# A change to a kernel

A Trainium2 kernel in raw Bass. Each change is traced through the code before it is run; then its result is given, and at the end why.

## The inputs

From the reference program:

~~~python
D_MODEL = 1024
BATCH = 1
SEQ = 1024
DEPTH = 1
MIX_WIDTH = D_MODEL
RWKV_WIDTH = MIX_WIDTH // 2
RWKV_HEAD_DIM = 64
RWKV_HEADS = RWKV_WIDTH // RWKV_HEAD_DIM
RWKV_DECAY_LORA = 64
RWKV_AAA_LORA = 64
RWKV_GATE_LORA = 128
RWKV_GN_EPS = 64e-5
GLA_WIDTH = MIX_WIDTH - RWKV_WIDTH
GLA_HEADS = 4
GLA_DV = GLA_WIDTH // GLA_HEADS
GLA_DK = GLA_DV // 2
GLA_KEY_WIDTH = GLA_HEADS * GLA_DK
GLA_GATE_LORA = 16
GLA_GATE_TEMP = 16.0
GLA_CHUNK = 64
CONV_WIDTH = 3
PLE_DIM = 256
D_FF = -(-8 * D_MODEL // (3 * 256)) * 256
NORM_EPS = 1e-6
RWKV_SPLITS = (RWKV_WIDTH, 2 * RWKV_WIDTH, 3 * RWKV_WIDTH,
               3 * RWKV_WIDTH + 2 * RWKV_DECAY_LORA,
               3 * RWKV_WIDTH + 2 * RWKV_DECAY_LORA + RWKV_AAA_LORA)
RWKV_IN_WIDTH = RWKV_SPLITS[-1] + RWKV_GATE_LORA
GLA_SPLITS = (2 * GLA_KEY_WIDTH + GLA_WIDTH, 2 * GLA_KEY_WIDTH + 2 * GLA_WIDTH)
GLA_IN_WIDTH = GLA_SPLITS[-1] + 2 * GLA_GATE_LORA
IN_WIDTH = RWKV_IN_WIDTH + GLA_IN_WIDTH
GRID_W = 64
def setup_inputs(seed=0):
    out = dict(first_inputs(seed))
    for name, value in second_inputs(seed + 1).items():
        if name != "x":
            out[name + "_2"] = value
    return out
def setup_inputs(seed=0):
    import zlib
    import numpy as np
    out = dict(_drawn_inputs(seed))
    spreads = {}
    factors = {'rwkv_ln_b': 5.857,
     'gla_a_up': 3.0,
     'ple_gate_b': 8.0,
     'ctx_2': 6.264,
     'c_ctx_2': 3.003,
     'b_ada_2': 3.407,
     'norm1_g_2': 8.0,
     'norm2_g_2': 22.074,
     'dw_bias_2': 36.919,
     'conv_ln_g_2': 51.803,
     'conv_ln_b_2': 47.371,
     'rpb_2': 25.1,
     'final_g_2': 21.769}
    for name, (base, spread) in spreads.items():
        noise = np.random.default_rng([zlib.crc32(name.encode()), seed]).standard_normal(out[name].shape)
        drawn = base * np.exp(spread * noise) if base else spread * noise
        out[name] = __import__('jax').numpy.asarray(drawn.astype(out[name].dtype))
    for name, factor in factors.items():
        out[name] = (out[name] * factor).astype(out[name].dtype)
    return out
~~~

## The kernel

This version passes the check below. Parts that the changes do not touch are left out, as marked.

~~~python
import math
from contextlib import ExitStack
import numpy as np
import concourse.bass as bass
from concourse import mybir
F32 = mybir.dt.float32
F32R = mybir.dt.float32r
ALU = mybir.AluOpType
ACTF = mybir.ActivationFunctionType
AX = mybir.AxisListType
PART = 128
TOK = 1024
# ... lines 13 to 21 left out
NSUB = 16
# ... lines 23 to 37 left out
def constants():
# ... lines 39 to 66 left out
    c["gram_mask"] = np.tile(m.reshape(CH, -1), (2, 1))
# ... lines 68 to 76 left out
    c["eye16"] = np.tile(np.eye(16, dtype=f).reshape(1, 1, 256), (32, 2, 1)).reshape(32, 512)
# ... lines 78 to 99 left out
    def one(self, *name):
        self.n += 1
        if name:
            self.at[name] = self.n
        return self.sem, self.step
# ... lines 105 to 113 left out
class Engine(Count):
    def __init__(self, nc, name, eng):
        super().__init__(nc, name, 1)
        self.queue, self.e, self.seen = eng, Mute(), {}
    def wait_ge(self, *marks):
        for counter, n in marks:
            if counter.real and n > self.seen.get(counter, 0):
                self.seen[counter] = n
                self.e.wait_ge(counter.sem, n * counter.step)
# ... lines 123 to 132 left out
def rep(ap, n):
    return ap.unsqueeze(1).to_broadcast([ap.shape[0], n] + list(ap.shape[1:]))
def rep_mid(ap, n):
    return ap.unsqueeze(2).to_broadcast([ap.shape[0], ap.shape[1], n, ap.shape[2]])
def rep_last(ap, n):
    return ap.to_broadcast([ap.shape[0], ap.shape[1], n])
H01 = [slice(0, 64), slice(64, 128)]
class Columns:
    def __init__(self):
        self.rows, self.at, self.n = [], {}, 0
    def add(self, name, ap2d):
        self.at[name] = self.n
        r = 0
        while r < ap2d.shape[0]:
            k = min(ap2d.shape[0] - r, PART - self.n % PART)
            self.rows.append((self.n, k, ap2d[r:r + k, :]))
            self.n += k
            r += k
class Kernel:
    def __init__(self, nc, ins, out):
        self.nc, self.i, self.out = nc, ins, out
        self.counters = []
        self.pe = self.engine("pe", nc.tensor)
        self.act = self.engine("act", nc.scalar)
        self.dve = self.engine("dve", nc.vector)
        self.pool = self.engine("pool", nc.gpsimd)
        self.sp = self.engine("sp", nc.sync)
        self.engines = (self.pe, self.act, self.dve, self.pool, self.sp)
        self.t_misc, self.t_h, self.t_st, self.t_in = (self.transfer(n) for n in ("t_misc", "t_h", "t_st", "t_in"))
        self.t_n, self.t_z, self.t_keep = (self.transfer(n) for n in ("t_n", "t_z", "t_keep"))
        self.t_k, self.t_r = ([self.transfer(f"{n}{k}") for k in range(8)] for n in ("t_k", "t_r"))
        self.t_b = [self.transfer(f"t_b{k}") for k in range(4)]
        self.t_lat = [self.transfer(f"t_lat{k}") for k in range(2)]
        self.t_zb, self.t_nb = self.transfer("t_zb"), self.transfer("t_nb")
        self.t_x = [self.transfer(f"t_x{k}") for k in range(3)]
        self.t_a = [self.transfer(f"t_a{k}") for k in range(4)]
        self.t_w = [self.transfer(f"t_w{n}") for n in range(2)]
        self.t_d = [self.transfer(f"t_d{n}") for n in range(2)]
        self.t_out = [self.transfer(f"t_out{n}") for n in range(2)]
        self.ps = nc.alloc_psum_tensor("ps", [PART, 8, HALF], F32)
        self.room, self.made, self.also = 0, 0, {}
        self.dram = {}
        for n, shape in (("h", (NBLK, PART, D)), ("rows", (4, D)), ("la", (NBLK, PART, 512)), ("sg", (2, NBLK + 1, PART, RW)), ("lo", (3, PART, TOK)),
                         ("nd", (2, LANES, PART, CH)), ("zd", (2, 8, 4, 2, 2, 16, 16)), ("v", (PART, 4, TOK)), ("y_gla", (PART, 4, TOK)),
                         ("rpb", (HEADS, RPB_R, GRID, PART))):
            self.dram[n] = nc.dram_tensor(f"{n}_dram", shape, F32, kind="Internal").ap()
    def engine(self, name, queue):
        e = Engine(self.nc, name, queue)
        self.counters.append(e)
        return e
    def transfer(self, name):
        t = Count(self.nc, name, 16)
        self.counters.append(t)
        return t
    def sb(self, name, shape, dt=F32):
        n = 4
        for s in shape[1:]:
            n *= s
        self.made += 1
        t = self.nc.alloc_sbuf_tensor_at(f"{name}_{self.made}", shape, dt, offset=self.base + self.room)
        self.room += -(-n // 32) * 32
        assert self.base + self.room <= self.nc.sbuf_usable_end, (name, self.room)
        return t
    def meet(self, me, name, *more):
# ... lines 197 to 221 left out
        i, sb = self.i, self.sb
# ... lines 223 to 250 left out
    def plan_block1(self):
        sb = self.sb
# ... lines 253 to 294 left out
        self.room = r6
        self.gsum_raw = sb("gsum_raw", [PART, 2 * GSLOT * CH])
        self.room = r2 + 4 * 4 * TOK
        self.g_E = [sb("g_E", [PART, 4, GSLOT, CH]) for k in range(2)]
        self.room = r3 + 75 * TOK + TOK // 2
        self.g_o = sb("g_o", [PART, 4, TOK])
        self.room = r3 + 17 * TOK * 4 + 256
        self.rp = sb("b_rp", [HEADS * RPB_R, PART])
        self.room = r3 + 64 * TOK - 4 * TOK
        self.g_tmp = sb("g_tmp", [PART, 2, TOK])
        self.room = r2
        self.rkv = sb("r_rkv", [PART, 12, TOK])
        r4 = self.room
        put = self.put
        self.rw = [[put(112 + 4 * k, "rwr", [PART, D]) for k in range(3)], [put(124 + 4 * k, "rwh", [PART, D], F32R) for k in range(2)],
                   [put(112 + 4 * k, "rwl", [PART, D], F32R) for k in range(3)]]
        self.r_zp = [put(132 + 4.03125 * k, "r_zp", [PART, TOK + 2]) for k in range(2)]
        self.r_sh = [put(140.0625, "r_sh", [PART, TOK]), put(196, "r_sh", [PART, TOK])]
        self.r_alo, self.r_aup = put(144.0625, "r_alo", [CH, TOK]), put(148.0625, "r_aup", [CH, RW])
        self.r_hsel, self.r_omka, self.eye = put(151, "r_hsel", [PART, 2]), put(151.0625, "r_omka", [PART, 4]), put(150.5, "eye", [PART, CH])
        self.bb, self.kk = put(152, "r_bb", [PART, 4, TOK]), put(168, "r_kk", [PART, 4, TOK])
        self.r_wlo, self.r_sglo, self.r_inv = put(152, "r_wlo", [PART, TOK]), put(160, "r_sglo", [PART, TOK]), put(164, "r_inv", [PART, TOK])
        self.r_w0, self.r_sg, self.r_wup = put(96, "r_w0", [PART, 2, RW]), [put(100 + 4 * k, "r_sg", [PART, 2, RW]) for k in range(2)], put(108, "r_wup", [PART, RW])
        self.r_kw = [put(100 + 4 * k, "r_wide", [PART, TOK]) for k in range(2)]
        self.r_t = [put(at, "r_t", [PART, TOK]) for at in (96, 108, 96, 196)]
        self.mod_rows = put(148.0625, "mod_rows", [DC, 4 * PART])
        self.VT = put(96, "s_VT", [PART, NSUB, 4, CH])
        self.room = self.r0 + 112 * 1024
# ... lines 323 to 329 stand in the diff
        self.room = self.r0 + 150 * 1024 + 800
        self.F, self.last = [sb("s_F", [PART, LANES, 1]) for k in range(3)], sb("s_last", [PART, LANES, 1])
        self.room = self.r0 + 32 * 1024
        self.AR, self.MM = ([sb(n, [PART, LANES, 2, CH]) for k in range(3)] for n in ("s_AR", "s_MM"))
        self.ZZ = [sb("s_ZZ", [PART, 4, 2, 2, CH]) for k in range(2)]
        self.room = self.r0 + 184 * 1024
        self.BKT, self.ZZ2, self.Z16 = [sb("s_BKT", [PART, LANES, 2, CH]) for k in range(3)], sb("s_ZZ2", [PART, LANES, 2, CH]), sb("s_Z16", [32, 2, 2, 16, 16])
        self.room = self.r0 + 16 * 1024
        self.NM, self.BK = [sb("s_NM", [PART, LANES, 2, CH]) for k in range(3)], sb("s_BK", [PART, LANES, 2, CH])
        self.r_sglo2, self.r_gup, self.r_hones = put(116, "r_sglo", [PART, TOK]), put(120, "r_gup", [PART, RW]), put(122, "r_hones", [PART, PART])
        self.r_hsel2, self.r_v = put(122.5, "r_hsel", [PART, 2]), put(168, "r_v", [PART, 4, TOK])
        self.r_sq, self.r_wide = [put(at, "r_sq", [PART, TOK]) for at in (124, 128)], [put(at, "r_wide", [PART, TOK]) for at in (112, 136)]
    def split_ring(self, name):
        return [[self.sb(name + part, [PART, D], F32 if part == "r" else F32R) for k in range(2)] for part in "rhl"]
    def put(self, kb, name, shape, dt=F32):
        self.room = self.r0 + int(1024 * kb)
        return self.sb(name, shape, dt)
    def plan_tail(self):
        put, wide, rows = self.put, [PART, DC, TOK], [PART, NBLK, D]
        hf, row = [PART, DC, HALF], [PART, D]
        self.o_w, self.o_wh, self.ys = put(32, "o_w", [PART, DC, D]), put(140, "o_wh", [PART, DC, D], F32R), put(172, "ys_h", wide, F32R)
        self.o_wl, self.ys_l = put(32, "o_wl", [PART, DC, D], F32R), put(0, "ys_l", wide, F32R)
        self.H = put(64, "H", rows)
        self.hn = [(put(96, "hn_h0", hf, F32R), put(112, "hn_l0", hf, F32R)), (put(32, "hn_h1", hf, F32R), put(48, "hn_l1", hf, F32R))]
        self.n_post, self.hs, self.n_pre = put(128, "n_post", row), put(132, "hs", row), put(136, "n_pre", row)
        self.hs4 = [put(188 + 4 * t, "hs4", row) for t in range(4)]
        self.fsum, self.act_g, self.act_h = put(0, "fsum", rows), put(128, "act_g", [PART, TOK]), put(132, "act_h", [PART, TOK])
        self.f1 = self.mlp_tiles(2, uw=156, uh=140, ul=156, dw=172, dl=172, dh=180, hh=188, hl=196)
# ... lines 358 to 473 left out
        sp, w = self.sp, blocks[j]
# ... lines 475 to 480 left out
        sp, w = self.sp, blocks[j]
# ... lines 482 to 503 left out
    def split_low(self, eng, tag, ring, blocks, j):
        n = blocks[j].shape[0] // PART * blocks[j].shape[1]
        eng.wait_ge(self.act[tag, "wh", j])
        if j >= 2:
            eng.wait_ge(self.pe[tag, j - 2])
        eng.e.tensor_tensor(ring[2][j % 2][:, 0:n], ring[0][j % 2][:, 0:n], ring[1][j % 2][:, 0:n].bitcast(F32), ALU.subtract) \
            .then_inc(*eng.one(tag, "wl", j))
# ... lines 511 to 571 left out
    def setup_sp(self):
        sp = self.sp
        sp.e.dma_start(self.ident[:], self.i["k_ident"]).then_inc(*self.t_misc.one("ident"))
        sp.wait_ge(self.dve["zeroed"])
        for at, k, src in self.columns.rows:
            sp.e.dma_start(self.rows[at % PART:at % PART + k, at // PART, 0:src.shape[1]], src).then_inc(*self.t_misc.one("rows"))
        self.meet(sp, "setup")
    def setup_pe(self):
        pe = self.pe
        pe.wait_ge(self.t_misc["rows"])
# ... lines 582 to 632 left out
    def gla_in_sp(self):
        sp, i, blocks = self.sp, self.i, self.gla_blocks()
# ... lines 635 to 641 left out
        for d in range(2):
            sp.e.dma_start(self.g_aup[16 * d:16 * d + 16, 256 * d:256 * d + 256], i["gla_a_up"][0, d]).then_inc(*self.t_misc.one())
            sp.e.dma_start(self.g_ab[:, 256 * d:256 * d + 256], i["gla_a_b"][0, d:d + 1, :].to_broadcast([PART, 256])) \
                .then_inc(*self.t_misc.one("g_ab"))
# ... lines 646 to 652 left out
        sp.e.dma_start(self.dram["rpb"].rearrange("h r q c -> (h r) q c"), rep(self.rp[:], GRID)).then_inc(*self.t_h.one("rpb"))
# ... lines 654 to 656 left out
        sp.e.dma_start(self.dram["la"].rearrange("n p c -> p n c"), self.g_la[:]).then_inc(*self.t_misc.one("la"))
        self.meet(sp, "gla_in", self.t_misc["la"], self.t_h["rpb"])
    def gla_in_pe(self):
        pe, blocks = self.pe, self.gla_blocks()
        def decays(t):
            pe.wait_ge(self.dve["alo"], self.t_misc["g_ab"], self.act["x_inv"])
# ... lines 663 to 666 left out
        after = {(j, 1): (lambda t=j - 2: decays(t)) for j in range(2, 6)}
        after[0, 1] = lambda: self.over_pe("x", NBLK, self.x_w[0][:].rearrange("p a b -> p (a b)"))
# ... lines 669 to 674 left out
    def gla_in_act(self):
# ... lines 676 to 685 left out
        act.e.activation(two(self.g_inv[:]), self.ps[:, 6:8, :], ACTF.Copy).then_inc(*act.one("x_inv"))
        act.wait_ge(act["cc"])
        hs = (slice(0, NBLK // 2), slice(NBLK // 2, NBLK))
        for j in range(13):
# ... lines 690 to 698 left out
            if j == 4:
                act.c.activation(self.g_qkv[:, 0:2, :], self.g_qkv[:, 0:2, :], ACTF.Copy, scale=CH ** -0.5).then_inc(*act.one())
# ... lines 701 to 711 left out
    def gla_in_dve(self):
# ... lines 713 to 726 left out
        for j in range(13):
# ... lines 728 to 734 left out
            to = self.g_alo[:] if j == 0 else z[:, 1:TOK + 1] if j < 9 else o[:]
            dve.c.tensor_tensor(two(to), self.bank2(j, rows), two(self.g_inv[0:rows]), ALU.mult).then_inc(*dve.one("g_read", j))
# ... lines 737 to 746 left out
            for t in (2 * j - 4, 2 * j - 3) if 2 <= j < 6 else ():
                dve.wait_ge(self.pe["g_la", t], self.t_misc["g_ab"])
# ... lines 749 to 761 left out
    def gla_scan_sp(self):
        sp, i, la = self.sp, self.i, self.dram["la"]
        sp.e.dma_start(self.g_eye[:], i["k_stack_eye"]).then_inc(*self.t_misc.one())
        sp.e.dma_start(self.gsum_raw[:], i["k_gsum"]).then_inc(*self.t_misc.one())
        sp.e.dma_start(self.gmask[:].rearrange("p a c -> p (a c)"), i["k_gla_mask"]).then_inc(*self.t_misc.one("gmask"))
# ... lines 767 to 797 left out
    def gla_scan_pe(self):
# ... lines 799 to 807 left out
        pe.wait_ge(act["gsum"], act["g_VT", 3], dve["g_VT", 7], self.t_misc["gmask"])
# ... lines 809 to 862 left out
    def gla_scan_act(self):
        pe, act, dve, ps = self.pe, self.act, self.dve, self.ps
        L = [slice(0, 2), slice(2, 4)]
        self.gla_high_act(0)
        act.wait_ge(self.t_misc["gmask"])
        self.part_act(self.gsum[:].rearrange("p a c -> p (a c)"), self.gsum_raw[:], "gsum")
        for b in range(4):
            act.wait_ge(pe["g_VT", b])
            act.e.activation(self.g_VT[:, 2 * b:2 * b + 2].rearrange("p c l v -> p (c l v)"), ps[:, b, :], ACTF.Copy).then_inc(*act.one("g_VT", b))
# ... lines 872 to 879 left out
        def keys(n, d):
            act.wait_ge(pe["g_sc", n, d])
            act.e.activation(self.g_KeT[n % 2][:, L[d]], ps[:, 2 + 2 * d:4 + 2 * d, 448:512], ACTF.Copy).then_inc(*act.one("g_KeT", n, d))
        for u in range(-2, NSUB):
            n, g = u + 1, u + 2
            if 0 <= u < NSUB - 1:
                act.wait_ge(dve["g_S", u - 1])
                for l in range(4):
                    last = (CH - 1, 0)[l // 2]
                    act.e.activation(self.g_S[(u + 1) % 2][:, l, :], self.g_S[u % 2][:, l, :], ACTF.Copy,
# ... lines 890 to 896 left out
            if 0 <= u < NBLK:
                act.wait_ge(pe["g_oo", u])
                for d in range(2):
                    act.e.activation(self.gla_out_of(u, d), self.gla_made(d), ACTF.Copy).then_inc(*act.one("g_o", u))
# ... lines 901 to 909 left out
    def gla_scan_dve(self):
        pe, act, dve, ps = self.pe, self.act, self.dve, self.ps
        L = [slice(0, 2), slice(2, 4)]
# ... lines 913 to 916 left out
        dve.wait_ge(act["gsum"], self.t_misc["gmask"])
        def scores(n, d):
            SM, P = self.g_SM[d], self.g_P[n % 2][:, L[d]]
            last = (CH - 1, 0)[d]
            dve.wait_ge(act["g_KeT", n, d])
            dve.c.tensor_tensor(SM[:], ps[:, 2 + 2 * d:4 + 2 * d, 0:GLEV * CH + 1], rep(self.gmask[:, d], 2), ALU.mult).then_inc(*dve.one("g_sm", n, d))
# ... lines 923 to 927 left out
        for u in range(-2, NSUB):
# ... lines 929 to 933 left out
            for d in range(2) if g < NSUB else ():
                W, E = self.gla_tokens(g, d), self.g_E[g % 2][:, L[d]]
                dve.wait_ge(act["g_E", g, 1, d])
                dve.e.tensor_tensor(self.g_Kb[g % 2][:, L[d]], rep_mid(self.g_qkv[:, 2:4, W], GLEV + 1), E[:, :, 0:GLEV + 1], ALU.mult).then_inc(*dve.one())
                if u >= 0:
                    dve.wait_ge(pe["g_oo", u])
                dve.e.tensor_tensor(self.g_Qs[g % 2][:, L[d]], rep_mid(self.g_qkv[:, 0:2, W], GLEV + 1), E[:, :, 1:GSLOT], ALU.mult).then_inc(*dve.one("g_Qs", g, d))
            if 0 <= u < NSUB - 1:
                S = self.g_S[(u + 1) % 2][:].rearrange("p (d l) v -> p d (l v)", d=2)
# ... lines 943 to 996 left out
    def rwkv_in_sp(self):
        sp, i, blocks, sg = self.sp, self.i, self.rwkv_blocks(), self.dram["sg"]
# ... lines 999 to 1002 left out
        for dst, src in ((self.r_hsel[:], i["k_head_sel"]), (self.r_aup[:], i["rwkv_a_up"][0]), (self.eye[:], i["k_stack_eye"])):
            sp.e.dma_start(dst, src).then_inc(*self.t_misc.one())
        for d in range(2):
            sp.e.dma_start(self.r_wup[CH * d:CH * d + CH, :], i["rwkv_w_up"][0, d]).then_inc(*self.t_misc.one())
            sp.e.dma_start(self.r_w0[:, d, :], i["rwkv_w0"][0, d:d + 1, :].to_broadcast([PART, RW])).then_inc(*self.t_misc.one("r_small"))
# ... lines 1008 to 1026 left out
        for t, n in ((self.tri[:].rearrange("p a b -> p (a b)"), i["k_tri"]), (self.gram_mask[:].rearrange("p a b c -> p (a b c)"), i["k_gram_mask"]),
                     (self.lev_mask[:].rearrange("p a b c -> p (a b c)"), i["k_lev_mask"][:, 4 * 2 * CH:])):
            sp.e.dma_start(t, n).then_inc(*self.t_misc.one())
# ... lines 1030 to 1032 left out
        sp.e.dma_start(self.eye16[:].rearrange("p d b c -> p (d b c)"), i["k_eye16"]).then_inc(*self.t_misc.one("r_const"))
# ... lines 1034 to 1037 left out
    def rwkv_job_pe(self, kind, n):
        pe, act, dve, ps = self.pe, self.act, self.dve, self.ps
        if kind == "sg":
            pe.wait_ge(self.t_misc["r_small"], act["r_wlo"], dve["sg", n - 1] if n else act["xr_inv"])
# ... lines 1042 to 1066 left out
    def rwkv_in_pe(self):
        blocks, after = self.rwkv_blocks(), {}
# ... lines 1069 to 1080 left out
        self.pe.wait_ge(self.t_misc["r_const"], self.act["av", 3])
# ... lines 1082 to 1088 left out
    def rwkv_job_act(self, kind, n):
# ... lines 1090 to 1105 left out
        elif kind == "VT":
# ... lines 1107 to 1109 left out
            act.e.activation(self.VT[:, :, n, :], self.ps[:, 6:8, :].rearrange("p b (t c) -> p (b t) c", c=CH), ACTF.Copy).then_inc(*act.one("VT", n))
    def rwkv_in_act(self):
        act, dve, blocks = self.act, self.dve, self.rwkv_blocks()
        act.wait_ge(self.pe["xr", "over"])
        act.e.activation(two(self.r_inv[:]), self.ps[:, 6:8, :], ACTF.Copy).then_inc(*act.one("xr_inv"))
# ... lines 1115 to 1191 left out
            dve.c.scalar_tensor_tensor(out=s[0:rows], in0=s[0:rows], scalar=0.5, in1=z[0:rows, 1:TOK + 1], op0=ALU.mult, op1=ALU.subtract) \
                .then_inc(*dve.one())
            if j >= 11:
                dve.wait_ge(self.pe["VT", j - 11], self.t_k[j - 11]["v", j - 11])
            dve.c.scalar_tensor_tensor(out=dst, in0=s[0:rows], scalar=mu, in1=z[0:rows, 1:TOK + 1], op0=ALU.mult, op1=ALU.add) \
                .then_inc(*dve.one("r_sh", j))
            if j in (4, 6, 7, 9, 11, 12, 14):
                self.ada_bias_dve(4 + (4, 6, 7, 9, 11, 12, 14).index(j))
            if (j + 1, 0) in self.RJOBS:
                self.rwkv_job_dve(*self.RJOBS[j + 1, 0])
            if j == 10:
                self.scaled_keys_dve(2)
            if 11 <= j < 14:
                self.scaled_kk_dve(j - 11)
        self.scaled_keys_dve(3)
        self.scaled_kk_dve(3)
        self.ada_bias_dve(11)
        self.ada_gain_dve()
        dve.wait_ge(self.pe["mod_rows"])
        dve.e.tensor_copy(self.mod_rows[:], self.ps[0:DC, 5, :]).then_inc(*dve.one("mod_rows"))
        self.meet(dve, "rwkv_in")
    def rwkv_zero_pool(self):
        pool = self.pool
        pool.wait_ge(self.pe["r", 14])
        for x in (self.ZZ[0][:], self.ZZ[1][:], self.B[:, 0:4, :]):
            pool.e.memset(x, 0.0).then_inc(*pool.one())
    def blocks_there(self, eng, counter, n, ks):
# ... lines 1219 to 1225 stand in the diff
        if n >= 2:
            eng.wait_ge(self.pe["l4", n - 2, 1], self.dve["zz", n - 2, 1])
        for k in ks:
            eng.e.dma_start(self.ZZ[n % 2][16 * k:16 * k + 16, :, :, :, 16 * (k % 4):16 * (k % 4) + 16].rearrange("i x d w c -> i (x d w) c"),
                            zd[n % 2, k].rearrange("x d w i c -> i (x d w) c")).then_inc(*counter.one("in", n))
    def rwkv_scan_sp(self):
        sp, sg, pe, dve = self.sp, self.dram["sg"], self.pe, self.dve
        nd, zd = self.dram["nd"], self.dram["zd"]
# ... lines 1234 to 1255 stand in the diff
                         (self.r_sglo2[:], self.dram["lo"][2])):
            sp.e.dma_start(dst, src).then_inc(*self.t_misc.one("ro"))
        sp.e.dma_start(self.r_v[:], self.dram["v"]).then_inc(*self.t_keep.one("v_back"))
        self.meet(sp, "rwkv_scan", self.t_misc["ro"], self.t_keep["v_back"])
    def hb(self, d, b, at=0):
        return self.ps[:, 4 * d + b, at:at + 256].rearrange("p (l t) -> p l t", t=CH)
    def fb(self, d, b):
        return self.ps[:, 4 * d + b, :].rearrange("p (l t) -> p l t", t=PART)
    def heads_pe(self, d, b, wide, at, terms, *name):
        pe = self.pe
        for x in range(4):
            for H in H01:
                for n, (lhsT, rhs) in enumerate(terms):
                    r, at_x = rhs(4 * d + x, H), x * wide + at
                    mm = pe.e.matmul(self.ps[H, 4 * d + b, at_x:at_x + r.shape[-1]], lhsT(4 * d + x, H), r, start=(n == 0), stop=(n == len(terms) - 1))
        mm.then_inc(*pe.one(*name))
    def cum_pe(self, t):
        pe = self.pe
        pe.wait_ge(self.t_in["sig", t])
        for d in range(2):
            for x in range(4):
                mm = pe.e.matmul(self.ps[:, 4 * d + 3, blk(x)], self.sig[:, d, blk(x)], self.tri[:, d, :], start=True, stop=True)
            mm.then_inc(*pe.one("cum", t, d))
    def right_sides_pe(self, u):
        pe, act, dve = self.pe, self.act, self.dve
        tok = [w[0] // CH for w in self.gla_where(u // 2, u % 2)]
        S, AR, MM = self.S[u % 2], self.AR[u % 3], self.MM[u % 3]
        for d in range(2):
            pe.wait_ge(dve["scaled", u, d], self.pool["zero"])
            if u:
                pe.wait_ge(act["U", u - 1, d], self.yes(u - 1)["y", u - 1, d])
            self.heads_pe(d, 2, CH, 0, ((lambda l, H: MM[H, l, 0, :], lambda l, H: self.VT[H, tok[l // 4], l % 4, :]),
# ... lines 1288 to 1290 left out
    def rwkv_scan_pe(self):
        pe, act, dve, ps = self.pe, self.act, self.dve, self.ps
        for u in range(-2, NSUB):
            n, m = u + 2, u + 1
            sums = u % 2 == 0 and (u + 4) // 2 < NBLK
            if u >= 0:
                tok = [w[0] // CH for w in self.gla_where(u // 2, u % 2)]
                S, XT, AR, BKT, MM, NM = self.S[u % 2], self.XT[u % 2], self.AR[u % 3], self.BKT[u % 3], self.MM[u % 3], self.NM[u % 3]
                v = lambda l, H: self.VT[H, tok[l // 4], l % 4, :]
            if n < NSUB:
                AR_n = self.AR[n % 3]
                for w, name in ((0, "gb"), (1, "gk")):
# ... lines 1303 to 1313 left out
            if u == NSUB - 1:
                pe.wait_ge(self.t_misc["ro"])
# ... lines 1316 to 1327 left out
            if u >= 0:
                for d in range(2):
                    self.heads_pe(d, 2, CH, 0, ((lambda l, H: S[H, l, :], lambda l, H: AR[H, l, 1, :]), (v, lambda l, H: MM[H, l, 1, :]),
                                                (lambda l, H: self.U[H, l, :], lambda l, H: NM[H, l, 1, :])), "yy", u, d)
            if n < NSUB:
                for d in range(2):
                    pe.wait_ge(dve["nm", n, d])
# ... lines 1335 to 1345 left out
            if 0 <= m < NSUB:
                NM_m, ZZ, ZZ2 = self.NM[m % 3], self.ZZ[m % 2], self.ZZ2
                pe.wait_ge(self.t_z["in", m], self.t_zb["in", m])
# ... lines 1349 to 1371 left out
    def exps_act(self, t):
        act, pe, dve, ps = self.act, self.pe, self.dve, self.ps
        L = [slice(0, 4), slice(4, 8)]
        for d in range(2):
            cum = ps[:, 4 * d + 3, :].rearrange("p (l s t) -> p l s t", l=4, s=2)
            inc, edge, end = (slice(1, CH + 1), slice(0, CH))[d], (slice(0, 1), slice(CH, CH + 1))[d], (slice(CH - 1, CH), slice(0, 1))[d]
            act.wait_ge(pe["cum", t, d])
            if t:
                act.wait_ge(dve["pr", 2 * t - 1])
            act.e.activation(self.Eb[:, L[d], :, inc], cum, ACTF.Exp).then_inc(*act.one())
            act.e.activation(self.Eb[:, L[d], :, edge], cum[:, :, :, end], ACTF.Exp, scale=-1.0).then_inc(*act.one())
            act.e.activation(self.En[:, L[d]], cum, ACTF.Exp, scale=-1.0).then_inc(*act.one("Ei", t, d))
    def rwkv_scan_act(self):
        pe, act, dve, ps = self.pe, self.act, self.dve, self.ps
        L = [slice(0, 4), slice(4, 8)]
        for u in range(-2, NSUB):
            if u >= 0:
                for d in range(2):
                    act.wait_ge(pe["rh", u, d])
                    act.e.activation(self.Rn[:, L[d]], self.hb(d, 2), ACTF.Copy, scale=-1.0).then_inc(*act.one("Rn", u, d))
                for d in range(2):
                    act.wait_ge(pe["uu", u, d])
                    act.e.activation(self.U[:, L[d]], self.hb(d, 2, 256), ACTF.Copy).then_inc(*act.one("U", u, d))
            if 0 <= u < NSUB // 2:
                for d in range(2):
                    tok = self.gla_where(u // 2, u % 2)[d][0]
                    act.wait_ge(pe["yy", u, d])
                    act.e.activation(self.B[:, 0:4, tok:tok + CH], self.hb(d, 2), ACTF.Copy).then_inc(*act.one("y", u, d))
            if u + 2 < NSUB:
                for d in range(2):
# ... lines 1402 to 1407 stand in the diff
    def rwkv_scan_pool(self):
# ... lines 1409 to 1429 stand in the diff
            p, q, k = 15 - s, s, 15 - s
            zn, nn = 512, 256
            part = self.tmp16[:, 0:2 * k * (s + 1)].rearrange("p (d i c) -> p d i c", d=2, i=k)
            rows = both(Z, zn + (q + 1) * 16, p, [[16, k], [1, s + 1]])
            pivot = both(Z, zn + q * 16, p * 16 + p, [[0, k], [1, s + 1]])
            col = both(N, nn + (q + 1) * 16 + q, p, [[16, k], [0, s + 1]])
            dve.c.tensor_tensor(part, col, pivot, ALU.mult).then_inc(*dve.one())
            dve.c.tensor_tensor(rows, rows, part, ALU.subtract).then_inc(*dve.one())
        if end == 15:
            dve.c.tensor_copy(self.Z16[:, :, 0], self.Z16[:, :, 1].rearrange("p d i c -> p d c i")).then_inc(*dve.one("x16", n))
    def rwkv_scan_dve(self):
        pe, act, dve, ps = self.pe, self.act, self.dve, self.ps
        L = [slice(0, 4), slice(4, 8)]
        rkv = self.rkv
        dve.e.memset(self.last[:], 1.0).then_inc(*dve.one())
        dve.wait_ge(self.t_misc["r_const"])
        for d in range(2):
            dve.at["scaled", 0, d] = dve.n
        def both(x, y):
            return bass.AP(tensor=x.tensor, offset=x.offset, ap=[x.ap[0], [y.offset - x.offset, 2]] + list(x.ap[1:]))
        def products(n):
            t, AR, BK, F = n // 2, self.AR[n % 3], self.BK, self.F[n % 3]
            (tok, s), (tok_b, s_b) = self.gla_where(t, n % 2)
            W, W_b = slice(tok, tok + CH), slice(tok_b, tok_b + CH)
            def decays(at, at_b):
                return both(self.Eb[:, L[0], s, at:at + CH], self.Eb[:, L[1], s_b, at_b:at_b + CH])
            def lanes(x):
                return x.rearrange("p (d x) t -> p d x t", d=2)
            Ei, Ex, En = decays(1, 0), decays(0, 1), both(self.En[:, L[0], s], self.En[:, L[1], s_b])
            end = both(self.Eb[:, L[0], s, CH:CH + 1], self.Eb[:, L[1], s_b, 0:1])
            dve.wait_ge(act["Ei", t, 0], act["Ei", t, 1])
            if n >= 3:
                dve.wait_ge(pe["yy", n - 3, 1])
            if n:
                dve.wait_ge(pe["tr", n - 1, 1])
            dve.c.tensor_tensor(lanes(F[:]), lanes(self.last[:]), end, ALU.mult).then_inc(*dve.one())
            dve.e.tensor_tensor(lanes(AR[:, :, 0]), both(self.kk[:, :, W], self.kk[:, :, W_b]), Ex, ALU.mult).then_inc(*dve.one())
            dve.e.tensor_tensor(lanes(BK[:, :, 0]), both(self.bb[:, :, W], self.bb[:, :, W_b]), En, ALU.mult).then_inc(*dve.one())
# ... lines 1468 to 1474 stand in the diff
                S, Sn = self.S[u % 2], self.S[(u + 1) % 2]
                for d in range(2):
# ... lines 1477 to 1487 stand in the diff
                    dve.e.tensor_tensor(Sn[:, L[d]], Sn[:, L[d]], rep_last(self.F[m % 3][:, L[d]], CH), ALU.mult).then_inc(*dve.one("scaled", m, d))
            if u >= NSUB // 2:
                for d in range(2):
                    tok = self.gla_where(u // 2, u % 2)[d][0]
                    yv = self.B[:, 0:4, tok:tok + CH]
                    dve.wait_ge(pe["yy", u, d], act["y", NSUB - 1 - u, 1 - d])
                    dve.e.tensor_tensor(yv, yv, self.hb(d, 2), ALU.add).then_inc(*dve.one("y", u, d))
            if u == NSUB - 2:
                for c in range(4):
                    self.rwkv_rk_dve(c)
            if u + 3 < NSUB:
                products(u + 3)
            if 0 <= m < NSUB:
                for d in range(2):
                    dve.wait_ge(pe["p4", m, d])
                    dve.e.tensor_tensor(self.T[:, L[d]], self.hb(d, 0), rep(self.lev_mask[:, 0, d], 4), ALU.mult).then_inc(*dve.one("t4", m, d))
            if 0 <= m < NSUB:
                for d in range(2):
                    dve.wait_ge(pe["l4", m, d])
                    dve.e.tensor_tensor(self.ZZ2[:, L[d]], self.ZZ[m % 2][:, :, d],
                                        self.fb(d, 1).rearrange("p l (w c) -> p l w c", w=2), ALU.subtract).then_inc(*dve.one("zz", m, d))
# ... lines 1509 to 1522 stand in the diff
        sp.e.dma_start(self.B[:, 4:8, :], self.dram["y_gla"]).then_inc(*self.t_in.one("y_gla_back"))
        self.chunks_sp("o", self.o_w, "w_out")
        sp.wait_ge(self.pe["ro_sums", 3])
        self.row_sp(self.n_post, self.i["norm_mix_post"], self.t_b[0], "n_post")
        sp.wait_ge(self.pe["ro_bonus", 3])
        for t in range(NBLK):
            sp.e.dma_start(self.H[:, t, :], self.i["x"].rearrange("b (n p) c -> n p (b c)", p=PART)[t]).then_inc(*self.t_r[t].one("x", t))
        self.meet(sp, "rwkv_out", self.t_in["y_gla_back"])
    def chunks_sp(self, tag, dst, name, *free):
        self.sp.wait_ge(*free)
        for k in range(DC):
            self.sp.e.dma_start(dst[:, k, :], self.i[name][0][blk(k), :]).then_inc(*self.t_k[k].one(tag, k))
    def chunk_high_act(self, tag, high, x, k):
        self.act.wait_ge(self.t_k[k][tag, k])
        self.part_act(high[:, k, :], x[:, k, :], tag, "wh", k)
    def low_in_place(self, eng, low, x, high, *name):
        eng.e.tensor_tensor(low, x, high.bitcast(F32), ALU.subtract).then_inc(*eng.one(*name))
    def head_sum_pe(self, src, base, *name):
        pe = self.pe
        for h in range(2):
            mm = pe.e.matmul(self.ps[:, base + h, :], self.r_hones[:], src[:, half(h)], start=True, stop=True)
        mm.then_inc(*pe.one(*name))
    def rwkv_bonus_pe(self, c, base):
        self.pe.wait_ge(self.dve["ro_rk", c])
        self.head_sum_pe(self.rkv[:, c, :], base, "ro_bonus", c)
    def rwkv_out_pe(self):
        pe, dve, act = self.pe, self.dve, self.act
# ... lines 1550 to 1596 left out
    def rwkv_out_act(self):
# ... lines 1598 to 1606 left out
        def wide(c):
# ... lines 1608 to 1610 left out
            act.e.activation(self.r_wide[c % 2][:].rearrange("p (b h w) -> p b h w", b=NBLK, h=2),
                             self.st[:, 1, 16 * c:16 * c + 16].rearrange("p (b h) -> p b h", h=2).unsqueeze(3).to_broadcast([PART, NBLK, 2, CH]),
                             ACTF.Copy).then_inc(*act.one("ro_wide", c))
# ... lines 1614 to 1715 left out
        act.e.activation(junk, x, ACTF.Square, accum_out=self.st[:, 0, c]).then_inc(*act.one(tag, "sq", t))
# ... lines 1717 to 1754 left out
        sp, i = self.sp, self.i
# ... lines 1756 to 1822 left out
        sp, pe = self.sp, self.pe
# ... lines 1824 to 1843 left out
    def part_act(self, high, x, *name):
        self.act.e.activation(high, x, ACTF.Copy).then_inc(*self.act.one(*name))
    def part_dve(self, low, x, high, *name):
        self.dve.e.tensor_tensor(low, x, high.bitcast(F32), ALU.subtract).then_inc(*self.dve.one(*name))
    def mlp_pe(self, tag, f, nblk, nb, x, read, turn, ready, between=lambda: None):
        pe, act, dve, ps = self.pe, self.act, self.dve, self.ps
        def ups(g, order):
# ... lines 1851 to 1853 left out
            for b, h in order:
                pair = b if nb == 2 else s
                back = g - 1 if nb == 2 else g - 2
                if h == 0:
                    pe.wait_ge(read(back, b) if back >= 0 else dve[{"f": "n1", "m": "n7"}[tag], "h", NBLK - 2 + pair])
# ... lines 1859 to 2003 left out
    def ple_sp(self):
        sp, i, pe = self.sp, self.i, self.pe
        sp.wait_ge(pe["f", "up", self.LAST, 1])
        sp.e.dma_start(self.p_row[:], i["p"].rearrange("a b (n p) c -> p (a b n) c", p=PART)).then_inc(*self.t_in.one("p"))
        sp.e.dma_start(self.pj[:], i["ple_proj"][0].rearrange("(c p) n -> p c n", p=PART)).then_inc(*self.t_misc.one("pj"))
# ... lines 2009 to 2070 left out
    def ple_act(self):
        act, pe, dve = self.act, self.pe, self.dve
        act.wait_ge(self.t_misc["pj"], dve["f", "hl", self.LAST])
# ... lines 2074 to 2084 left out
        for t in range(NBLK):
            act.wait_ge(pe["pp", t])
            act.e.activation(two(self.e[:, t, :]), self.bank2(t), ACTF.Copy).then_inc(*act.one("e", t))
        self.h2_high_act(0)
        self.h2_high_act(1)
        for t in range(NBLK + 1):
            if t == NBLK - 1:
                act.wait_ge(dve["gb", t])
                self.split_high_act("u", self.cw, self.in2_blocks(), 0)
            if t < NBLK:
                act.wait_ge(dve["gb", t])
# ... lines 2096 to 2120 left out
    def ple_dve(self):
# ... lines 2122 to 2141 left out
        for t in range(NBLK + 1):
# ... lines 2143 to 2147 left out
            if t < NBLK:
                dve.wait_ge(pe["gate", t])
                dve.c.tensor_tensor(self.bank2(t), self.bank2(t), two(self.b_row[:]), ALU.add).then_inc(*dve.one("gb", t))
# ... lines 2151 to 2169 left out
    def ada_act(self, q):
        act, g, k = self.act, q // DC, q % DC
        act.wait_ge(self.t_a[q % 4]["aw", q])
        for who in self.ada_whos(q):
# ... lines 2174 to 2177 left out
            to = self.a_t[who] if k else (self.a_x, self.a_c)[who][g % 2]
            act.e.activation(to[:], self.aw[q % 4][:], ACTF.Copy, scale=self.cc[:, k, who:who + 1]).then_inc(*act.one("ada", q, who))
# ... lines 2180 to 2215 left out
    def mixers2_sp(self):
        sp, i, pe, act, dve = self.sp, self.i, self.pe, self.act, self.dve
        blocks = self.in2_blocks()
        sp.e.dma_start(self.crow[:], i["ctx_2"].rearrange("a (n p) c -> p (a n) c", p=PART)).then_inc(*self.t_in.one("ctx"))
        sp.e.dma_start(self.swap[:], i["k_swap"]).then_inc(*self.t_misc.one("swap"))
        for j in range(2, 20):
            self.split_load_sp("u", self.cw, blocks, j, self.pool if j == 2 else self.dve)
            if j == 15:
                sp.wait_ge(pe["VV", 3])
                sp.e.dma_start(self.rope[0][:], i["k_rope_cos"]).then_inc(*self.t_misc.one())
                sp.e.dma_start(self.rope[1][:], i["k_rope_sin"]).then_inc(*self.t_misc.one("rope"))
        sp.wait_ge(dve["ln_sum"])
        sp.e.dma_start(self.cmask[:], i["k_col_mask"]).then_inc(*self.t_misc.one())
        sp.e.dma_start(self.aeye[:], i["k_stack_eye"]).then_inc(*self.t_misc.one("a_const"))
# ... lines 2230 to 2266 left out
    def swap_pe(self, c, src, base, *ready):
        pe = self.pe
        pe.wait_ge(self.t_misc["swap"], *ready)
# ... lines 2270 to 2295 left out
        after = {(j, 0): (lambda j=j: self.context_product_pe(j)) for j in range(8, 16)}
        after[0, 0] = lambda: self.hx_turn_pe(NBLK - 2)
        after[1, 0] = lambda: self.hx_turn_pe(NBLK - 1)
        after[1, 1] = self.context_pe
        for n in range(4):
            after[9 + n, 1] = lambda n=n: self.values_turn_pe(n)
        after[13, 1] = lambda: self.swap_pe(4, self.kr[:, 0, :], 6, act["u", 12], act["VV", 3])
        after[15, 1] = lambda: self.swap_pe(5, self.kr[:, 1, :], 6, act["u", 13], dve["rope", 4])
# ... lines 2304 to 2317 left out
    def mixers2_act(self):
# ... lines 2319 to 2326 left out
        for j in range(20):
# ... lines 2328 to 2338 left out
            elif j < 12:
# ... lines 2340 to 2342 left out
                act.e.activation(two(self.vT[n % 2][:]), self.bank2(j), ACTF.Copy).then_inc(*act.one("u", j))
                if n:
                    act.wait_ge(pe["VV", n - 1])
                act.e.activation(self.vcT[:], self.ps[:, 4, 0:CTX], ACTF.Copy).then_inc(*act.one("kvc", j))
                act.at["vT", n] = act.n
                self.values_out_act(n - 1)
            else:
                dst = self.q[:, j - 16, :] if j >= 16 else self.kr[:, j - 12, :]
                act.e.activation(two(dst), self.bank2(j), ACTF.Copy, scale=self.SC if j >= 16 else 1.0).then_inc(*act.one("u", j))
                if j < 16:
                    act.e.activation(self.kc[:, j - 12, :], self.ps[:, 4, 0:CTX], ACTF.Copy).then_inc(*act.one("kvc", j))
# ... lines 2354 to 2376 left out
    def values_out_act(self, n):
# ... lines 2378 to 2381 left out
        act.e.activation(self.VVe[:, :, blk(n)], self.turned(6), ACTF.Copy).then_inc(*act.one())
        act.e.activation(self.vc[:, :, blk(n)], self.ps[:, 5, 0:CTX].rearrange("p (a c) -> p a c", a=2), ACTF.Copy).then_inc(*act.one("VV", n))
    def mixers2_dve(self):
# ... lines 2385 to 2411 left out
        def rope(c, base):
            src, dst = (self.q[:, c, :], self.qr[:, c, :]) if c < 4 else (self.kr[:, c - 4, :], self.kr[:, c - 4, :])
            dve.wait_ge(pe["rope", c], self.t_misc["rope"])
# ... lines 2415 to 2482 left out
        sp = self.sp
        self.meet(sp, "attention")
    def attention_pe(self):
# ... lines 2486 to 2527 left out
        pe.wait_ge(self.t_misc["a_const"])
# ... lines 2529 to 2544 left out
    def attention_act(self):
# ... lines 2546 to 2557 left out
        def turned(g, n):
# ... lines 2559 to 2561 left out
            act.e.activation(self.PT[:, 2 * n * HALF:(2 * n + 1) * HALF], ps[:, 4 + 2 * n, :], ACTF.Copy).then_inc(*act.one("PT", g, n))
        def folded(t):
            act.wait_ge(pe["fold", t])
            for n in range(2):
                tok = (2 * t + n) * GRID
                act.e.activation(self.Ya[:, :, tok:tok + GRID], ps[:, 7, :].rearrange("p (u n c) -> p n u c", u=4, n=2)[:, n], ACTF.Copy).then_inc(*act.one("Y", t))
# ... lines 2568 to 2579 left out
    def attention_dve(self):
        pe, act, dve, ps = self.pe, self.act, self.dve, self.ps
        dve.wait_ge(self.t_misc["a_const"])
        def softmax(g):
            t, pr = divmod(g, 4)
            nctx, high, s_win, s_ctx = self.a_st[t % 2]
            if t == 0:
                dve.e.tensor_tensor(self.bias[:, pr], self.bias[:, pr], rep(self.cmask[:], RPB_R), ALU.add).then_inc(*dve.one("bias"))
# ... lines 2588 to 2623 left out
        sp, i = self.sp, self.i
# ... lines 2625 to 2658 left out
    def y2_high_act(self, t):
        act = self.act
        act.e.activation(self.y2_h[:, 0:4, blk(t)], self.Ya[:, :, blk(t)], ACTF.Copy).then_inc(*act.one())
        act.e.activation(self.y2_h[:, 4:8, blk(t)], self.Yc[:, :, blk(t)], ACTF.Copy).then_inc(*act.one("y2_h", t))
# ... lines 2663 to 2772 left out
        sp, out = self.sp, self.out.rearrange("b (n p) c -> n p (b c)", p=PART)
# ... lines 2774 to 2795 left out
~~~

## The check

Each version is built for the chip and then run in the instruction-level simulator with its race detector on. The run must end, and the outputs must be finite and agree with the reference within bounds. A version can fail by a data race, a semaphore race, a deadlock, NaN or inf, wrong values, a read of memory that it has not written, or a refusal by the build. The simulator fills memory that was never written with NaN and refuses most reads of bytes that still belong to an earlier tile.

## Change 1, to the kernel above

~~~diff
--- before.py
+++ after.py
@@ -323,7 +323,7 @@
         self.tri, self.gram_mask, self.lev_mask = sb("tri", [PART, 2, PART]), sb("gram_mask", [PART, 2, 2, CH]), sb("lev_mask", [PART, 2, 2, CH])
         self.sig = sb("sig", [PART, 2, RW])
         self.En, self.Eb = sb("s_En", [PART, LANES, 2, CH]), sb("s_Eb", [PART, LANES, 2, CH + 1])
-        self.eye16, self.N16 = sb("eye16", [32, 2, 16, 16]), sb("s_N16", [32, 2, 16, 16])
+        self.eye16, self.N16 = sb("eye16", [32, 2, 16, 16]), [sb("s_N16", [32, 2, 16, 16]) for k in range(2)]
         self.XT, self.S = ([sb(n, [PART, LANES, CH]) for k in range(2)] for n in ("s_XT", "s_S"))
         self.T, self.Rn, self.U = (sb(n, [PART, LANES, CH]) for n in ("s_T", "s_Rn", "s_U"))
         self.tmp16 = put(150, "s_tmp16", [32, 128])
@@ -1219,7 +1219,7 @@
         nd = self.dram["nd"]
         for k in ks:
             for d in range(2):
-                eng.e.dma_start(self.N16[4 * k:4 * k + 4, d], nd[n % 2, 4 * d:4 * d + 4, 16 * k:16 * k + 16, 16 * (k % 4):16 * (k % 4) + 16]) \
+                eng.e.dma_start(self.N16[n % 2][4 * k:4 * k + 4, d], nd[n % 2, 4 * d:4 * d + 4, 16 * k:16 * k + 16, 16 * (k % 4):16 * (k % 4) + 16]) \
                     .then_inc(*counter.one("in", n))
     def inverse_back(self, eng, counter, n, ks):
         zd = self.dram["zd"]
@@ -1234,22 +1234,23 @@
         def sig(t):
             sp.wait_ge(pe["cum", t - 1, 1])
             sp.e.dma_start(self.sig[:], sg[:, t].rearrange("d p c -> p d c")).then_inc(*self.t_in.one("sig", t))
+        def back(n):
+            sp.wait_ge(dve["x16", n])
+            sp.e.dma_start(zd[n % 2].rearrange("k x d w i c -> (k x) (d w i c)"), self.Z16[:].rearrange("p d w i c -> p (d w i c)")) \
+                .then_inc(*self.t_z.one("out", n))
+            sp.wait_ge(self.t_z["out", n], self.pool["zero"])
+            self.inverse_back(sp, self.t_z, n, range(0, 8, 2))
         sig(1)
         for n in range(NSUB):
             sp.wait_ge(dve["nm", n, 1])
             sp.e.dma_start(nd[n % 2].rearrange("l p c -> p l c"), self.NM[n % 3][:, :, 0, :]).then_inc(*self.t_n.one("out", n))
-            if n:
-                sp.wait_ge(self.t_z["out", n - 1], self.pool["zero"])
-                self.inverse_back(sp, self.t_z, n - 1, range(0, 8, 2))
             sp.wait_ge(self.t_n["out", n])
             self.blocks_there(sp, self.t_n, n, range(0, 5))
+            if n:
+                back(n - 1)
             if n % 2 and (n + 3) // 2 < NBLK:
                 sig((n + 3) // 2)
-            sp.wait_ge(dve["x16", n])
-            sp.e.dma_start(zd[n % 2].rearrange("k x d w i c -> (k x) (d w i c)"), self.Z16[:].rearrange("p d w i c -> p (d w i c)")) \
-                .then_inc(*self.t_z.one("out", n))
-        sp.wait_ge(self.t_z["out", NSUB - 1])
-        self.inverse_back(sp, self.t_z, NSUB - 1, range(0, 8, 2))
+        back(NSUB - 1)
         i = self.i
         sp.wait_ge(dve["pr", NSUB - 1])
         for dst, src in ((self.r_hones[:], i["k_head_ones"]), (self.r_hsel2[:], i["k_head_sel"]), (self.r_gup[:], i["rwkv_g_up"][0]),
@@ -1402,6 +1403,8 @@
                     act.wait_ge(pe["tr", u + 2, d])
                     act.e.activation(self.BKT[(u + 2) % 3][:, L[d]].rearrange("p l w c -> p l (w c)"), self.fb(d, 0), ACTF.Copy) \
                         .then_inc(*act.one("BKT", u + 2, d))
+                act.wait_ge(self.t_z["out", u + 1] if u + 1 >= 0 else self.t_misc["r_const"])
+                act.e.activation(self.Z16[:, :, 1], self.eye16[:], ACTF.Copy).then_inc(*act.one("one", u + 2))
             if u % 2 == 0 and (u + 4) // 2 < NBLK:
                 self.exps_act((u + 4) // 2)
         self.meet(act, "rwkv_scan")
@@ -1409,21 +1412,19 @@
         pool = self.pool
         pool.e.memset(self.S[0][:], 0.0).then_inc(*pool.one("zero"))
         for n in range(NSUB + 1):
+            if n < NSUB:
+                pool.wait_ge(self.t_n["out", n])
+                self.blocks_there(pool, self.t_nb, n, range(5, 8))
             if n:
                 pool.wait_ge(self.t_z["out", n - 1], pool["zero"])
                 self.inverse_back(pool, self.t_zb, n - 1, range(1, 8, 2))
-            if n < NSUB:
-                pool.wait_ge(self.t_misc["r_const"])
-                pool.e.tensor_copy(self.Z16[:, :, 1], self.eye16[:]).then_inc(*pool.one("one", n))
-                pool.wait_ge(self.t_n["out", n])
-                self.blocks_there(pool, self.t_nb, n, range(5, 8))
         self.meet(self.pool, "rwkv_scan")
     def substitute_dve(self, n, first, end):
         dve = self.dve
         if first == 0:
-            dve.wait_ge(self.pool["one", n])
+            dve.wait_ge(self.act["one", n])
             dve.wait_ge(self.t_n["in", n], self.t_nb["in", n])
-        N, Z = self.N16[:, 0], self.Z16[:, 0, 1]
+        N, Z = self.N16[n % 2][:, 0], self.Z16[:, 0, 1]
         def both(x, second, first, rest):
             return bass.AP(tensor=x.tensor, offset=x.offset + first, ap=[x.ap[0], [second - first, 2]] + rest)
         for s in range(first, end):
@@ -1468,7 +1469,14 @@
             dve.e.tensor_tensor(lanes(AR[:, :, 1]), both(rkv[:, 0:4, W], rkv[:, 0:4, W_b]), Ei, ALU.mult).then_inc(*dve.one())
             dve.e.tensor_tensor(lanes(BK[:, :, 1]), both(rkv[:, 4:8, W], rkv[:, 4:8, W_b]), En, ALU.mult).then_inc(*dve.one())
             dve.c.tensor_copy(lanes(self.last[:]), end).then_inc(*dve.one("pr", n))
+        def masked(w, n):
+            to, name = ((self.NM[n % 3], "nm"), (self.MM[n % 3], "mm"))[w]
+            for d in range(2):
+                dve.wait_ge(pe[("gb", "gk")[w], n, d])
+                dve.e.tensor_tensor(to[:, L[d]].rearrange("p l a b -> p l (a b)"), self.fb(d, w),
+                                    rep(self.gram_mask[:, d].rearrange("p a b -> p (a b)"), 4), ALU.mult).then_inc(*dve.one(name, n, d))
         products(0)
+        masked(0, 0)
         for u in range(-2, NSUB):
             n, m = u + 2, u + 1
             if 0 <= u < NSUB - 1:
@@ -1477,11 +1485,7 @@
                     dve.wait_ge(pe["ss", u, d])
                     dve.e.tensor_tensor(Sn[:, L[d]], S[:, L[d]], self.hb(d, 3), ALU.add).then_inc(*dve.one("S", u, d))
             if n < NSUB:
-                for w, to, name in ((0, self.NM[n % 3], "nm"), (1, self.MM[n % 3], "mm")):
-                    for d in range(2):
-                        dve.wait_ge(pe[("gb", "gk")[w], n, d])
-                        dve.e.tensor_tensor(to[:, L[d]].rearrange("p l a b -> p l (a b)"), self.fb(d, w),
-                                            rep(self.gram_mask[:, d].rearrange("p a b -> p (a b)"), 4), ALU.mult).then_inc(*dve.one(name, n, d))
+                masked(1, n)
             if u >= 0 and m < NSUB:
                 dve.wait_ge(dve["S", u, 1])
                 for d in range(2):
@@ -1509,14 +1513,14 @@
                 for d in range(2):
                     dve.wait_ge(pe["p5", m, d])
                     dve.e.tensor_tensor(self.T[:, L[d]], self.hb(d, 0), rep(self.lev_mask[:, 1, d], 4), ALU.mult).then_inc(*dve.one("t5", m, d))
-            if n < NSUB:
-                self.substitute_dve(n, 0, 4)
             if 0 <= m < NSUB:
                 for d in range(2):
                     dve.wait_ge(pe["l5", m, d])
                     dve.e.tensor_tensor(self.XT[m % 2][:, L[d]], self.ZZ2[:, L[d], 1], self.hb(d, 1), ALU.subtract).then_inc(*dve.one("xt", m, d))
+            if n + 1 < NSUB:
+                masked(0, n + 1)
             if n < NSUB:
-                self.substitute_dve(n, 4, 15)
+                self.substitute_dve(n, 0, 15)
         self.meet(dve, "rwkv_scan")
     def rwkv_out_sp(self):
         sp = self.sp
~~~

### Trace

1. Hunks in order.
 - N16 becomes two `[32, 2, 16, 16]` tiles.
 - `blocks_there` writes `N16[n % 2]`.
 - `rwkv_scan_sp` gains `back(n)`. In each trip, `blocks_there(n)` now precedes `back(n - 1)`, which sends Z16 out and issues `inverse_back`. `sig` comes after that.
 - ACT writes the identity into `Z16[:, :, 1]` and marks `one`.
 - Pool loses that copy and the `r_const` wait. It reads blocks n before `inverse_back(n - 1)`.
 - `substitute_dve` waits for `act["one", n]` and reads `N16[n % 2]`.
 - DVE gets `masked(w, n)`. The NM mask for n+1 moves to the end of trip u, and `substitute_dve(n, 0, 15)` follows whole.

2. Space. Bytes from r0+112K: three masks 3072, sig 4096, En 4096, Eb 4160, eye16 2048, N16 now 4096, XT and S 8192, T/Rn/U 6144. The sum is 35904, so the end is 147.0625K. `tmp16` sits at 150K and `mod_rows` at 148.0625K. Of the tiles loaded during the scan after `pr` 15, those at 116K to 122.5K and 8 bytes lie over sig and En, which did not move. The new end reaches neither `tmp16` nor `mod_rows`.

3. The ACT operand. `Z16[:, :, 1]` is `[32, 2, 16, 16]`, fp32 in SBUF, and so is `eye16`. ScalarE may read and write both. For n=0 the wait is `t_misc["r_const"]`, the last mark after the eye16 load. For n≥1 it is `t_z["out", n - 1]`. That DMA follows `x16` n-1, so both DVE's use of Z16 and the DMA's read are finished. DVE then waits `act["one", n]`. The identity is ordered on both sides.

4. Can DVE and PE deadlock on the early mask? At u=-2: `masked(0, 0)`, `masked(1, 0)`, `products(1)` (waits `tr` 0), then `masked(0, 1)` waits `gb` 1. PE issues `gb` 1 in its trip u=-1, once trip -2 is done; that needs nm 0 and the sig 1 load, issued before SP's loop. At u=5: n=7, m=6. `masked(0, 8)` needs PE trip 6 to start. PE trip 5 needs t4, t5 and zz of 6, all issued earlier on DVE, and ZZ 6, which depends on `x16` 6 from DVE trip 4. `products(8)` came earlier in the same trip. At u=12, `masked(0, 15)` is the last; u=13 skips it. The gb waits in lines 1303 to 1313 are left out; nothing printed makes gb depend on `x16` n.

5. ACT, SP and Pool cycles. ACT trip u waits `t_z["out", u + 1]`, whose source is `back(u + 1)` in SP trip u+2. That needs nm u+2 and `x16` u+1, both from the end of DVE trip u-1. DVE there needed `act["one", u + 1]` from ACT trip u-1. The chain runs backwards in time. `sig(t)` is issued in SP trip 2t-3 = u+1 after `back(u)`, needing `x16` u from DVE trip u-2 and `pe["cum", t - 1, 1]` from PE trip u-2, so PE's `cum` at u is fed. For u=0 this is sig 2 in SP trip 1, after `x16` 0. The final `back(15)` follows DVE trip 13 and feeds PE trip 14. Pool's n=16 trip only does the inverse of 15. No cycle appears.

6. NM ring. `masked(0, u + 3)` writes `NM[u % 3]`, which PE's `yy` u still reads in that trip. Is it free? `products(u + 3)` earlier in the same DVE trip has `dve.wait_ge(pe["yy", n - 3, 1])`, which is `yy` u. SP's copy from that slot finished long before, since SP waits `t_n["out", n]`. This closes.

7. PSUM. `masked(0, n + 1)` reads bank 4d+0 after `gb` n+1. T from p5 was read from that bank earlier on DVE, and `tr` n+1 rewrites it only after nm n+1. ACT's BKT n copy also reads bank 4d; `gb` n+1 stands between it and this DVE read, and the gb wait on BKT is in a left-out line. Its PE-side requirement has not changed with the move.

8. N16 and DRAM. Blocks n+1 land in `N16[(n + 1) % 2]`, last read by substitute n-1. nm n+1 comes after `x16` n-1 in DVE order, and SP and Pool act only after nm n+1. nd is written at n+1 in the other half; the half of n is rewritten at n+2, after `x16` n waited both inputs. zd and Z16: `x16` n+1 comes after l5 n, which stands behind PE's waits on `t_z["in", n]` and `t_zb["in", n]`. These close.

9. Semaphore counts. Can `t_z["in", n]` be met by the increments of out n+1? Out n+1 needs `x16` n+1, behind l5 n and so behind PE's wait for in n. Closed. Now t_n: DVE waits `t_n["in", n]` in substitute n, but nm n+1 is marked before it. So SP can issue out n+1 on t_n, and Pool blocks n+1 on t_nb, before that wait. Previously nm n+1 came after `x16` n.

10. Following that. For n≥1, nm n+1 follows xt n-1, behind PE's waits for `t_z` and `t_zb` in n-1. The reordering places those DMAs after blocks n on the same queues. For n=0 no such DMA exists: blocks 0 are followed directly by out 1. The Trainium skill's DMA page says completion is not FIFO per issuing engine, and two DMAs in flight on one semaphore can satisfy an early wait. On silicon this leaves a real doubt. In the checked program the same shape stands: `swap` on t_misc is first waited in `swap_pe(4, ...)` after `VV` 3, while SP issues the rope loads on t_misc once `pe["VV", 3]` is there, with no printed wait for swap's completion. That suggests the check orders DMAs of one queue, though it does not prove it for Pool's queue.

11. Values. All 15 substitution steps still run in order. The identity is restored each trip, and the last step still makes the `x16` mark. Moving steps 0 to 3 after xt changes no operand, since tmp16, Z16 and N16 are not used by the level steps.

12. Weighing. No certain fault was found. The riskiest new access is the early write of `NM[(n + 1) % 3]`, closed by the `yy` n-3 wait in `products`. The remaining possible fault is the shared t_n and t_nb count of step 10, a semaphore race if same-queue DMAs are taken as unordered. The forecast is a pass, with that reservation.

Verdict before the run: it passes the check (chance of passing: 68 in 100).

### Result

The version failed with a semaphore race.

~~~text
SemaphoreRace: SP (I-577) increments semaphore 109:t_n from 176 to 192 and is not ordered after DVE (I-25010)'s wait for it >= 176, which can be met by SP (I-566) (incremented it to 32), SP (I-567) (incremented it to 48), SP (I-568) (incremented it to 64), SP (I-569) (incremented it to 80), SP (I-570) (incremented it to 96), SP (I-571) (incremented it to 112), SP (I-572) (incremented it to 128), SP (I-573) (incremented it to 144), SP (I-574) (incremented it to 160), SP (I-575) (incremented it to 176) and also by SP (I-567) (incremented it to 48), SP (I-568) (incremented it to 64), SP (I-569) (incremented it to 80), SP (I-570) (incremented it to 96), SP (I-571) (incremented it to 112), SP (I-572) (incremented it to 128), SP (I-573) (incremented it to 144), SP (I-574) (incremented it to 160), SP (I-575) (incremented it to 176) and this update: on hardware the wait may pass after either.
~~~

## Trying a fix

Steps 9 and 10 found it: DVE's wait for 176 is `t_n["in", 0]`, mark 11; SP's I-577 is out 1, mark 12. Early nm 1 releases it with blocks 0 unfinished. Pool's `t_nb` shares the slip, since sharing a queue does not order its increments.

~~~diff
--- before.py
+++ after.py
@@ -1244,4 +1244,6 @@
         for n in range(NSUB):
             sp.wait_ge(dve["nm", n, 1])
+            if n:
+                sp.wait_ge(self.t_n["in", n - 1])
             sp.e.dma_start(nd[n % 2].rearrange("l p c -> p l c"), self.NM[n % 3][:, :, 0, :]).then_inc(*self.t_n.one("out", n))
             sp.wait_ge(self.t_n["out", n])
@@ -1415,4 +1417,6 @@
             if n < NSUB:
                 pool.wait_ge(self.t_n["out", n])
+                if n:
+                    pool.wait_ge(self.t_nb["in", n - 1])
                 self.blocks_there(pool, self.t_nb, n, range(5, 8))
             if n:
~~~

Each issuer now waits for its own blocks n-1 before it adds to that counter, so every later increment follows the increments that DVE's wait counted. The awaited DMAs are already issued by the same engine, so no cycle arises, and no count or space changes. The early mask and both N16 tiles stay. The risk is a second fault in the left-out PE waits, where nm used to imply that S was read. Chance of passing: 77 in 100.

The patched version passed the check.

The run confirms that the two waits close the race; neither wait was tried alone, and the patched version was not run on a chip. It cures the fault: no DMA adds to `t_n` or `t_nb` until the issuer's earlier blocks have landed. SP gives up overlapping `out` n with its own blocks n-1 still in flight. The early mask, both `N16` tiles and `back` stay. The forecast's risk about left-out PE waits was a guess, and the check met no such fault.

## Why change 1 failed

The deciding rule is in the Trainium skill's DMA page: two DMAs in flight on one semaphore can satisfy a wait before the first has landed. The passing kernel marked nm 1 one trip later, after `substitute_dve(0, ...)` had waited for blocks 0. With that protection gone, a chip could read stale or unwritten `N16[0]`. No printed line of the changed version closes that window; it was not run on a chip.

The trace in hindsight. Step 9 had the fault: "nm n+1 is marked before it". Step 10 cited the page's rule that completion is not FIFO, then leaned on "in the checked program the same shape stands", and step 12 forecast a pass. That precedent was assumed. The rope loads follow `split_load_sp` for `j == 15`, while `swap_pe(4, ...)` runs at block 13. Lines that bear on that order are left out, so the precedent does not prove that the check orders DMAs of one queue.

The message refutes "the check orders DMAs of one queue" for these increments on one semaphore: it lets a later SP DMA's increment land without an earlier one's. For n≥1, step 10 took PE's waits for the inverse DMAs, issued after blocks n on the same queues, as protection; the run reported only the n=0 wait.

Counting 16 + 160 = 176, then asking what holds the next +16, would have settled it from the printed code. An answer need not be an ordering after DVE's wait: the patched version orders the next increment after the counted ones instead. Its Pool line covers the same hazard on `t_nb`, which no message named.

To carry over. When a change moves a mark that releases a DMA ahead of a wait on the semaphore which that DMA increments, count the wait's value and require the next increment to be ordered after the wait or after the increments that it counts; sharing a DMA queue supplies neither.
